# A change to a kernel

A Trainium2 kernel in raw Bass. Each change is traced through the code before it is run; then its result is given, and at the end why.

## The inputs

From the reference program:

~~~python
D_MODEL = 1024
BATCH = 1
SEQ = 512
DEPTH = 1
HEAD_DIM = 64
N_HEADS = D_MODEL // HEAD_DIM
MIX_WIDTH = N_HEADS * HEAD_DIM
N_HEADS_MOBA = N_HEADS // 4
N_HEADS_SB = N_HEADS // 4
N_HEADS_DIL = N_HEADS - N_HEADS_MOBA - N_HEADS_SB
MOBA_BLOCK = 256
MOBA_TOPK = 3
MOBA_QCHUNK = 32
SB_QBLOCK = 128
DIL_CONFIGS = ((128, 1), (512, 4), (2048, 16))
N_GROUPS = 4
EXPERTS_PER_GROUP = 4
MOE_TOPK = 2
D_EXPERT = D_MODEL // 4
NORM_EPS = 1e-6
NEG_INF = -1e30
kernel_name = "hymba_moba_stickbreak_dilated_hmoe"
_drawn_inputs = setup_inputs
def setup_inputs(seed: int = 0) -> dict:
    key = jax.random.key(seed)
    ks = jax.random.split(key, 16)
    f32 = jnp.float32
    D = D_MODEL
    def nrm(k, shape, scale):
        return jax.random.normal(k, shape, f32) * scale
    return {
        "x": nrm(ks[0], (BATCH, SEQ, D), 1.0),
        "ln1_g": 1.0 + nrm(ks[1], (DEPTH, D), 0.02),
        "w_in": nrm(ks[2], (DEPTH, D, 3 * MIX_WIDTH), D ** -0.5),
        "mix_norm_g": 1.0 + nrm(ks[3], (DEPTH, MIX_WIDTH), 0.02),
        "w_out": nrm(ks[4], (DEPTH, MIX_WIDTH, D), MIX_WIDTH ** -0.5),
        "ln2_g": 1.0 + nrm(ks[5], (DEPTH, D), 0.02),
        "w_group_router": nrm(ks[6], (DEPTH, D, N_GROUPS), D ** -0.5),
        "b_group_router": nrm(ks[7], (DEPTH, N_GROUPS), 0.01),
        "w_expert_router": nrm(ks[8], (DEPTH, N_GROUPS, D, EXPERTS_PER_GROUP), D ** -0.5),
        "b_expert_router": nrm(ks[9], (DEPTH, N_GROUPS, EXPERTS_PER_GROUP), 0.01),
        "w_gate": nrm(ks[10], (DEPTH, N_GROUPS, EXPERTS_PER_GROUP, D, D_EXPERT), D ** -0.5),
        "w_up": nrm(ks[11], (DEPTH, N_GROUPS, EXPERTS_PER_GROUP, D, D_EXPERT), D ** -0.5),
        "w_down": nrm(ks[12], (DEPTH, N_GROUPS, EXPERTS_PER_GROUP, D_EXPERT, D), D_EXPERT ** -0.5),
        "final_norm_g": 1.0 + nrm(ks[13], (D,), 0.02),
    }
def setup_inputs(seed=0):
    import zlib
    import numpy as np
    out = dict(_drawn_inputs(seed))
    spreads = {}
    factors = {'mix_norm_g': 3.708,
     'ln2_g': 3.196,
     'b_group_router': 8.0,
     'b_expert_router': 7.798,
     'final_norm_g': 2.746}
    for name, (base, spread) in spreads.items():
        noise = np.random.default_rng([zlib.crc32(name.encode()), seed]).standard_normal(out[name].shape)
        drawn = base * np.exp(spread * noise) if base else spread * noise
        out[name] = __import__('jax').numpy.asarray(drawn.astype(out[name].dtype))
    for name, factor in factors.items():
        out[name] = (out[name] * factor).astype(out[name].dtype)
    return out
~~~

## The kernel

This version passes the check below. Parts that the changes do not touch are left out, as marked.

~~~python
import concourse.bass as bass
from concourse import mybir
from contextlib import ExitStack
P = 128
SEQ, D = 512, 1024
HEADS, HD = 16, 64
TILES = SEQ // P
KC = D // P
PAIRS = HEADS // 2
SOFT_PAIRS = 6
GROUPS, PER_GROUP = 4, 4
EXPERTS = GROUPS * PER_GROUP
DE = D // 4
RC = DE // P
ROUTES = GROUPS + EXPERTS
TOPK = 2
SLOT_TURNS = SEQ // P
EPS = 1e-6
NEG = -1e30
UNITS = 2 * TILES
SETS = 4
EXPERT_TURNS = EXPERTS // SETS
WORDS = KC * 2 * DE + RC * D
COLS = SLOT_TURNS * EXPERTS
BIG = 1 << 20
SLOPES = [2.0 ** (-8.0 * (i + 1) / 4) for i in range(4)] + [2.0 ** (-8.0 * (i + 1) / 8) for i in range(8)]
MIX_GROUPS = [(0, 2), (2, 6), (6, 8)]
class Tally:
    def __init__(self, eng, sem):
        self.eng, self.sem, self.n, self.offset = eng, sem, 0, None
    def now(self):
        return self.n if self.offset is None else self.offset + self.n
    def mark(self, ins):
        ins.then_inc(self.sem, 1)
        self.n += 1
        return self.now()
    def wait(self, value=None):
        self.eng.wait_ge(self.sem, self.now() if value is None else value)
    def step(self, ins):
        self.mark(ins)
        self.wait()
    def enter(self, turn, per):
        self.first, self.per, self.offset = self.n, per, turn * per
    def leave(self, turns):
        assert self.n - self.first == self.per, (self.n - self.first, self.per)
        self.n, self.offset = self.first + turns * self.per, None
def decoder_layer(nc, x, gain1, w_qkv, gain_mix, w_out, gain2, w_route, b_route, w_expert, gain_final, out):
    F32, I32 = mybir.dt.float32, mybir.dt.int32
    U32 = mybir.dt.uint32
    ALU, ACT = mybir.AluOpType, mybir.ActivationFunctionType
    ctx = ExitStack()
    with ctx:
        def sb(name, shape, dt=F32):
            return ctx.enter_context(nc.sbuf_tensor(name, shape, dt))
        def sem(name):
            return ctx.enter_context(nc.semaphore(name))
        x_rows = sb("x_rows", [P, TILES, D])
        gain_row = sb("gain_row", [P, D])
        front = sb("front", [P, KC * SEQ + 3 * KC * P])
        hT = front[:, 0:KC * SEQ].rearrange("p (c t) -> p c t", c=KC)
        w_pair = front[:, KC * SEQ:].rearrange("p (s c m) -> p s c m", s=3, c=KC)
        set0, set1 = sb("set0", [P, WORDS]), sb("set1", [P, WORDS])
        mixer_w = sb("mixer_w", [P, PAIRS * D])
        wo = mixer_w[:, :].rearrange("p (c n) -> p c n", c=PAIRS)
        attn = sb("attn", [P, WORDS])
        sets = [set0[:, :], set1[:, :], mixer_w[:, 0:WORDS], attn[:, :]]
        o_all = sb("o_all", [P, PAIRS, SEQ])
        wide = sb("wide", [P, 2 * TILES * SEQ])
        at = [0]
        def part(region, words):
            at[0] += words
            return region[:, at[0] - words:at[0]]
# ... lines 73 to 80 left out
        SB_W = [SEQ - P * j for j in range(TILES)]
        SB_AT = [sum(SB_W[:j]) for j in range(TILES)]
        sb_n = sum(SB_W)
        soft = [wide[:, a * sb_n:(a + 1) * sb_n] for a in range(2)]
        stick = [wide[:, 2 * sb_n:3 * sb_n], attn[:, 0:sb_n]]
        h_rows = o_all[:, :, :].rearrange("p c t -> p (c t)").rearrange("p (t d) -> p t d", t=TILES)
        h2_rows = wide[:, :].rearrange("p (t d) -> p t d", t=TILES)
        h2T = front[:, 0:2 * D].rearrange("p (r c s) -> p r c s", r=2, c=KC)
        at[0] = 0
        x_slot = part(front, SETS * D).rearrange("p (r d) -> p r d", r=SETS)
        xT = part(front, 2 * D).rearrange("p (r c s) -> p r c s", r=2, c=KC)
        actT = part(front, 2 * DE).rearrange("p (r c s) -> p r c s", r=2, c=RC)
        assert at[0] <= KC * SEQ + 3 * KC * P
        y_slot = wide[:, :].rearrange("p (r d) -> p r d", r=SETS)
        o_flat = o_all[:, :, :].rearrange("p c t -> p (c t)")
        at[0] = 0
        act_t = part(o_flat, 4 * DE).rearrange("p (r f) -> p r f", r=4)
        slot_hot = part(o_flat, TOPK * TILES * P).rearrange("p (k t s) -> p k t s", k=TOPK, t=TILES)
        place_hot = part(o_flat, TOPK * TILES * COLS).rearrange("p (k t n) -> p k t n", k=TOPK, t=TILES)
        y_pairs = [set0[:, 0:2 * D], set0[:, 2 * D:4 * D], set1[:, 0:2 * D], set1[:, 2 * D:4 * D]]
        ident, ones = sb("ident", [P, P]), sb("ones", [P, P])
        neg_tri, neg_ones, before = sb("neg_tri", [P, P]), sb("neg_ones", [P, P]), sb("before", [P, P])
        slope = sb("slope", [P, 2 * SOFT_PAIRS])
# ... lines 104 to 135 left out
        dve_tick, pool_tick = sb("dve_tick", [1, UNITS]), sb("pool_tick", [1, 2 * SETS])
        fullest = sb("fullest", [1, 4])
        turns_i = sb("turns_i", [1, 2], I32)
        bank = [ctx.enter_context(nc.psum_tensor(f"bank{i}", [P, 512], F32)) for i in range(8)]
        S, T, O_BANK, PQ, PK, PV = bank[0:2], bank[2:4], bank[4], bank[5], bank[6], bank[7]
        h2_dram = nc.dram_tensor("h2_dram", [SEQ, D], F32).ap()
        y_dram = nc.dram_tensor("y_dram", [SEQ * TOPK, D], F32).ap()
        x_in, gain_in, small_in = [sem(f"x_in{t}") for t in range(TILES)], sem("gain_in"), sem("small_in")
        wqk_in, wv_in, wo_in = sem("wqk_in"), sem("wv_in"), sem("wo_in")
        expert_in = [sem(f"expert_in{b}") for b in range(SETS)]
        pool_own, act_own, dve_own, end_own, act_end = (sem(n) for n in ("pool_own", "act_own", "dve_own", "end_own", "act_end"))
        consts_ready, squares_done, gain1_used = sem("consts_ready"), sem("squares_done"), sem("gain1_used")
        iota_ready, count_ready, log_ready = sem("iota_ready"), sem("count_ready"), sem("log_ready")
        rows_ready, turned, hT_ready = sem("rows_ready"), sem("turned"), sem("hT_ready")
        q_done, k_done, v_done = sem("q_done"), sem("k_done"), sem("v_done")
        qk_ready, v_ready = sem("qk_ready"), sem("v_ready")
        score_done, biased, exp_done, normed = sem("score_done"), sem("biased"), sem("exp_done"), sem("normed")
        prob_turned, probT_ready, pv_done, o_ready = sem("prob_turned"), sem("probT_ready"), sem("pv_done"), sem("o_ready")
        z_done, abs_done, ln_done, soft_ready = sem("z_done"), sem("abs_done"), sem("ln_done"), sem("soft_ready")
# ... lines 155 to 170 left out
        def _(sp):
            for t in range(TILES):
                sp.dma_start(x_rows[:, t, :], x[t * P:(t + 1) * P, :]).then_inc(x_in[t], 16)
            sp.dma_start(gain_row[:, :], gain1.partition_broadcast(P)).then_inc(gain_in, 16)
            def load_qk(n):
                sp.dma_start(w_pair[:, 0:2, :, :], w_qkv[n, :, 0:2 * KC * P]
                             .rearrange("p (s c m) -> p s c m", s=2, c=KC)).then_inc(wqk_in, 16)
            def load_v(n):
                sp.dma_start(w_pair[:, 2, :, :], w_qkv[n, :, 2 * KC * P:3 * KC * P]
                             .rearrange("p (c m) -> p c m", c=KC)).then_inc(wv_in, 16)
            load_qk(0)
            load_v(0)
            sp.dma_start(gain_m[:, :], gain_mix).then_inc(small_in, 16)
            sp.dma_start(wr[:, :, :], w_route.rearrange("p (c n) -> p c n", c=KC)).then_inc(small_in, 16)
            sp.dma_start(br[:, :], b_route).then_inc(small_in, 16)
            sp.dma_start(wo, w_out.rearrange("p (c n) -> p c n", c=PAIRS)).then_inc(wo_in, 16)
            sp.wait_ge(rows_ready, TILES)
            sp.dma_start(gain_row[:, :], gain2.partition_broadcast(P)).then_inc(gain_in, 16)
            sp.wait_ge(k_done, 1)
            load_qk(1)
            sp.wait_ge(v_done, 1)
            load_v(1)
            for b in range(2):
                sp.dma_start(sets[b], w_expert[b]).then_inc(expert_in[b], 16)
            with sp.Fori(2, PAIRS) as n:
                sp.wait_ge(k_done, n)
                load_qk(n)
                sp.wait_ge(v_done, n)
                load_v(n)
            sp.wait_ge(mixed, TILES * 2)
            sp.dma_start(sets[2], w_expert[2]).then_inc(expert_in[2], 16)
            sp.dma_start(sets[3], w_expert[3]).then_inc(expert_in[3], 16)
            for t in range(TILES):
                sp.wait_ge(h2_ready, t + 1)
# ... lines 205 to 209 left out
            with sp.Fori(1, turns) as it:
                for b in range(SETS):
                    sp.wait_ge(y_done, it * (2 * SETS) + (2 * b + 2 - 2 * SETS))
                    sp.dma_start(sets[b], w_expert[(it % EXPERT_TURNS) * SETS + b, :, :]).then_inc(expert_in[b], 16)
            for b in range(SETS):
                sp.wait_ge(scattered[b], turns * 16)
            for t in range(TILES):
                sp.dma_start(y_pairs[t], y_dram[t * P * TOPK:(t + 1) * P * TOPK, :]
                             .rearrange("(p k) d -> p (k d)", k=TOPK)).then_inc(y_in[t], 16)
            for t in range(TILES):
                sp.wait_ge(out_ready, t + 1)
# ... lines 221 to 224 left out
        def _(pool):
            own = Tally(pool, pool_own)
            pool.memset(ident[:, :], 0.0).then_inc(pool_own, 1)
            pool.memset(neg_tri[:, :], -1.0).then_inc(pool_own, 1)
            pool.memset(before[:, :], 1.0).then_inc(pool_own, 1)
# ... lines 230 to 268 left out
            def gather(it, b):
                own.step(pool.tensor_copy(gather_at[:, b:b + 1], slot_of[:, bass.ds(it * SETS + b, 1)]))
                if not isinstance(it, int):
                    pool.tensor_tensor(pool_tick[:, b:b + 1], ones[0:1, 0:1], ones[0:1, 0:1], ALU.add)
                pool.indirect_dma_start(out=x_slot[:, b, :], out_offset=None, in_=h2_dram,
                                        in_offset=bass.IndirectOffsetOnAxis(ap=gather_at[:, b:b + 1].bitcast(U32), axis=0),
                                        bounds_check=last_token, oob_is_err=False).then_inc(gathered[b], 16)
            def scatter(it, b):
                pool.wait_ge(y0_copied, it * SETS + b + 1)
                pool.wait_ge(y1_copied, it * SETS + b + 1)
                own.step(pool.tensor_copy(scatter_at[:, b:b + 1], slot_to[:, bass.ds(it * SETS + b, 1)]))
                pool.tensor_tensor(pool_tick[:, SETS + b:SETS + b + 1], ones[0:1, 0:1], ones[0:1, 0:1], ALU.add)
                pool.indirect_dma_start(out=y_dram, out_offset=bass.IndirectOffsetOnAxis(ap=scatter_at[:, b:b + 1].bitcast(U32), axis=0),
                                        in_=y_slot[:, b, :], in_offset=None,
                                        bounds_check=last_row, oob_is_err=False).then_inc(scattered[b], 16)
# ... lines 284 to 292 left out
        def _(pe):
            pe.wait_ge(consts_ready, 1)
            pe.wait_ge(rows_ready, TILES)
            for c in range(KC):
                if c >= 2:
                    pe.wait_ge(hT_ready, c - 1)
                for t in range(TILES):
                    mm = pe.transpose(S[c % 2][:, t * P:(t + 1) * P], h_rows[:, t, c * P:(c + 1) * P], ident[:, :])
                mm.then_inc(turned, 1)
            def project_T(dst, s, done):
                for c in range(KC):
                    mm = pe.matmul(dst[:, :], w_pair[:, s, c, :], hT[:, c, :], start=(c == 0), stop=(c == KC - 1))
                mm.then_inc(done, 1)
            def project_v(n):
                pe.wait_ge(wv_in, n * 16 + 16)
                for t in range(TILES):
                    for c in range(KC):
                        mm = pe.matmul(PV[:, t * P:(t + 1) * P], hT[:, c, t * P:(t + 1) * P], w_pair[:, 2, c, :],
                                       start=(c == 0), stop=(c == KC - 1))
                mm.then_inc(v_done, 1)
            pe.wait_ge(hT_ready, KC)
            pe.wait_ge(wqk_in, 16)
            project_T(PQ, 0, q_done)
            project_T(PK, 1, k_done)
            def scores(n, u):
                a, i = divmod(u, TILES)
                w = (i + 1) * P
                if u >= 2:
                    pe.wait_ge(biased, n * UNITS + (u - 1))
                h = slice(a * HD, (a + 1) * HD)
                pe.matmul(S[u % 2][:, 0:w], qT[h, i * P:w], kT[h, 0:w], start=True, stop=True).then_inc(score_done, 1)
            def turn(n, u):
                a, i = divmod(u, TILES)
                pe.wait_ge(normed, n * UNITS + (u + 1))
                if u >= 2:
                    pe.wait_ge(probT_ready, n * UNITS + (u - 1))
                for j in range(i + 1):
                    mm = pe.transpose(T[u % 2][:, j * P:(j + 1) * P], prob[:, u % 4, j * P:(j + 1) * P], ident[:, :])
                mm.then_inc(prob_turned, 1)
            def values(n, a, src, ready):
                ready()
                pe.wait_ge(v_ready, n + 1)
                if a == 0:
                    pe.wait_ge(o_ready, n + 1)
                for j in range(TILES):
                    mm = pe.matmul(O_BANK[a * HD:(a + 1) * HD, j * P:SEQ], v_tok[:, j, a * HD:(a + 1) * HD], src(j),
                                   start=(j == 0), stop=(j == TILES - 1), skip_group_check=True)
                mm.then_inc(pv_done, 1)
            with pe.Fori(0, SOFT_PAIRS) as n:
                pe.wait_ge(qk_ready, 2 * n + 2)
                for u in range(UNITS):
                    scores(n, u)
                    if u == 1:
                        project_v(n)
                    if u >= 2:
                        turn(n, u - 2)
                    if u == 6:
                        values(n, 0, lambda j: probT[:, 0, j, j * P:SEQ],
                               lambda: pe.wait_ge(probT_ready, n * UNITS + TILES))
                pe.wait_ge(wqk_in, 16 * n + 32)
                project_T(PQ, 0, q_done)
                turn(n, UNITS - 2)
                project_T(PK, 1, k_done)
                turn(n, UNITS - 1)
                values(n, 1, lambda j: probT[:, 1, j, j * P:SEQ],
                       lambda: pe.wait_ge(probT_ready, n * UNITS + UNITS))
            Z = bank[0:4]
            def stick_z(n, a):
                g = 2 * (n - SOFT_PAIRS) + a
                h = slice(a * HD, (a + 1) * HD)
                for j in reversed(range(TILES)):
                    if g >= 1:
                        pe.wait_ge(stick_exp, (g - 1) * TILES + TILES - j)
                    pe.matmul(Z[j][:, 0:SB_W[j]], kT[h, j * P:(j + 1) * P], qT[h, j * P:SEQ], start=True, stop=False,
                              skip_group_check=True).then_inc(z_done, 1)
            def stick_tail(n, a):
                g = 2 * (n - SOFT_PAIRS) + a
                for j in reversed(range(TILES)):
                    pe.wait_ge(soft_ready, g * TILES + TILES - j)
                    for jj in reversed(range(j, TILES)):
                        mm = pe.matmul(Z[j][:, (jj - j) * P:SB_W[j]], (neg_tri if jj == j else neg_ones)[:, :],
                                       soft[a][:, SB_AT[jj]:SB_AT[jj] + SB_W[jj]], start=False, stop=(jj == j),
                                       skip_group_check=True)
                    mm.then_inc(stick_sum, 1)
            for n in range(SOFT_PAIRS, PAIRS):
                g = 2 * (n - SOFT_PAIRS)
                pe.wait_ge(qk_ready, 2 * n + 2)
                stick_z(n, 0)
                project_v(n)
                stick_tail(n, 0)
                stick_z(n, 1)
                if n + 1 < PAIRS:
                    pe.wait_ge(wqk_in, 16 * (n + 2))
                    project_T(PQ, 0, q_done)
                    project_T(PK, 1, k_done)
                for a in range(2):
                    if a == 1:
                        stick_tail(n, 1)
# ... lines 391 to 397 left out
            def turn_h2(t):
                pe.wait_ge(h2_ready, t + 1)
                for c in range(KC):
                    if c % 4 == 0 and t:
                        pe.wait_ge(h2T_ready, 2 * t - 1 + c // 4)
                    mm = pe.transpose(S[c // 4][:, (c % 4) * P:(c % 4 + 1) * P], h2_rows[:, t, c * P:(c + 1) * P], ident[:, :])
                    if c % 4 == 3:
                        mm.then_inc(turned2, 1)
            def route(t):
                o = bank[2][:, t * ROUTES:(t + 1) * ROUTES]
                pe.matmul(o, ones[0:1, :], br[:, :], start=True, stop=False)
                for c in range(KC):
                    if c % 4 == 0:
                        pe.wait_ge(h2T_ready, 2 * t + 1 + c // 4)
                    mm = pe.matmul(o, h2T[:, t % 2, c, :], wr[:, c, :], start=False, stop=(c == KC - 1))
                mm.then_inc(routed, 1)
            pe.wait_ge(wo_in, 16)
            pe.wait_ge(small_in, 48)
            pe.wait_ge(y_ready, PAIRS)
            for t in range(TILES):
                for half in range(2):
# ... lines 419 to 446 left out
            XT, GU, AT, Y = bank[0:2], bank[2:4], bank[4], bank[5:7]
            def turn_rows(it, b):
                pe.wait_ge(gathered[b], it * 16 + 16)
                for c in range(KC):
                    if c % 4 == 0 and not (isinstance(it, int) and it + b == 0):
                        pe.wait_ge(xT_ready, it * (2 * SETS) + 2 * b - 1 + c // 4)
                    mm = pe.transpose(XT[c // 4][:, (c % 4) * P:(c % 4 + 1) * P], x_slot[:, b, c * P:(c + 1) * P], ident[:, :])
                mm.then_inc(xT_done, 1)
            def gate_up(it, b, half):
                w = sets[b][:, 0:KC * 2 * DE].rearrange("p (c f) -> p c f", c=KC)
                if half == 0:
                    pe.wait_ge(expert_in[b], it * 16 + 16)
                    if not (isinstance(it, int) and b < 2):
                        pe.wait_ge(act_ready, it * SETS + b - 1)
                pe.wait_ge(xT_ready, it * (2 * SETS) + 2 * b + half + 1)
                for c in range(half * 4, half * 4 + 4):
                    mm = pe.matmul(GU[b % 2][:, :], xT[:, b % 2, c, :], w[:, c, :], start=(c == 0), stop=(c == KC - 1))
                if half:
                    mm.then_inc(gu_done, 1)
            def turn_act(it, b):
                pe.wait_ge(act_ready, it * SETS + b + 1)
                for c in range(RC):
                    mm = pe.transpose(AT[:, c * P:(c + 1) * P], act_t[:, 3, c * P:(c + 1) * P], ident[:, :])
                mm.then_inc(actT_done, 1)
            def down(it, b):
                w = sets[b][:, KC * 2 * DE:].rearrange("p (c d) -> p c d", c=RC)
                pe.wait_ge(actT_ready, it * SETS + b + 1)
                for half in range(2):
                    if not (isinstance(it, int) and it * SETS + b == 0):
                        pe.wait_ge((y0_copied, y1_copied)[half], it * SETS + b)
                    for c in range(RC):
                        mm = pe.matmul(Y[half][:, :], actT[:, b % 2, c, :], w[:, c, half * 512:(half + 1) * 512],
                                       start=(c == 0), stop=(c == RC - 1))
                    mm.then_inc(y_done, 1)
            def expert_step(it, b, first=False):
                before = (it, b - 1) if b else (it - 1, SETS - 1)
                gate_up(it, b, 0)
                if not first:
                    turn_act(*before)
                gate_up(it, b, 1)
                turn_rows(*((it, b + 1) if b + 1 < SETS else (it + 1, 0)))
                if not first:
                    down(*before)
# ... lines 490 to 501 left out
        def _(act):
            own = Tally(act, act_own)
            act.preload_act_table_set("natural_log_exp_and_others")
            def root(v, r, wait, done):
                wait()
                own.step(act.activation(r, v, ACT.Ln))
                act.activation(r, r, ACT.Exp, scale=-0.5).then_inc(done, 1)
            for t in range(TILES):
                act.wait_ge(x_in[t], 16)
                act.activation(h_rows[:, t, :], x_rows[:, t, :], ACT.Square, accum_out=ss[:, t:t + 1]).then_inc(squares_done, 1)
            root(var[:, :], rs[:, :], lambda: act.wait_ge(root_in, 1), root_ready)
            for c in range(KC):
                act.wait_ge(turned, c + 1)
                act.activation(hT[:, c, :], S[c % 2][:, :], ACT.Copy).then_inc(hT_ready, 1)
            act.wait_ge(count_ready, 1)
            act.activation(log_count[:, 1, :], count, ACT.Ln).then_inc(count_ready, 1)
            def evac_q(n):
                act.wait_ge(q_done, n + 1)
                act.activation(qT, PQ[:, :], ACT.Copy, scale=HD ** -0.5).then_inc(qk_ready, 1)
            def evac_k(n):
                act.wait_ge(k_done, n + 1)
                act.activation(kT, PK[:, :], ACT.Copy).then_inc(qk_ready, 1)
            evac_q(0)
            evac_k(0)
            def exponent(n, u):
                a, i = divmod(u, TILES)
                w = (i + 1) * P
                act.wait_ge(biased, n * UNITS + (u + 1))
                act.activation(prob[:, u % 4, 0:w], prob[:, u % 4, 0:w], ACT.Exp, bias=neg_max[:, u:u + 1], scale=-1.0,
                               accum_out=den[:, u:u + 1]).then_inc(exp_done, 1)
            def store_T(n, u):
                a, i = divmod(u, TILES)
                act.wait_ge(prob_turned, n * UNITS + (u + 1))
                act.activation(probT[:, a, 0:i + 1, i * P:(i + 1) * P],
                               T[u % 2][:, 0:(i + 1) * P].rearrange("p (j q) -> p j q", q=P), ACT.Copy).then_inc(probT_ready, 1)
            with act.Fori(0, SOFT_PAIRS) as n:
                for u in range(UNITS):
                    exponent(n, u)
                    if u >= 2:
                        store_T(n, u - 2)
                evac_q(n + 1)
                store_T(n, UNITS - 2)
                evac_k(n + 1)
                store_T(n, UNITS - 1)
            for n in range(SOFT_PAIRS, PAIRS):
                for a in range(2):
# ... lines 548 to 557 left out
                        cols = stick[a][:, SB_AT[j]:SB_AT[j] + SB_W[j]]
                        act.wait_ge(stick_sum, g * TILES + TILES - j)
                        act.activation(cols, bank[j][:, 0:SB_W[j]], ACT.Exp).then_inc(stick_exp, 1)
                    if a == 1 and n + 1 < PAIRS:
                        evac_q(n + 1)
                        evac_k(n + 1)
            for n in range(PAIRS):
                act.wait_ge(o_ready, n + 2)
                if n == 0:
                    act.wait_ge(pv_done, 2 * PAIRS)
                act.activation(probT[:, n // TILES, n % TILES, :], o_all[:, n, :], ACT.Square).then_inc(sq_ready, 1)
            for g in range(3):
                root((kT, qT, bias[:, 0, :])[g], prob[:, g, :],
                     lambda g=g: act.wait_ge(root_in, 2 + g), root_ready)
            def evac_h2T(t):
                for half in range(2):
                    act.wait_ge(turned2, 2 * t + half + 1)
                    act.activation(h2T[:, t % 2, 4 * half:4 * half + 4, :],
                                   bank[half][:, :].rearrange("p (c s) -> p c s", c=4), ACT.Copy).then_inc(h2T_ready, 1)
            for t in range(TILES):
                act.wait_ge(x1_ready, 2 * t + 2)
# ... lines 579 to 592 left out
            def evac_xT(it, b):
                act.wait_ge(xT_done, it * SETS + b + 1)
                for half in range(2):
                    act.activation(xT[:, b % 2, 4 * half:4 * half + 4, :],
                                   bank[half][:, :].rearrange("p (c s) -> p c s", c=4), ACT.Copy).then_inc(xT_ready, 1)
            def silu_exp(it, b):
                act.wait_ge(gu_done, it * SETS + b + 1)
                if not (isinstance(it, int) and it * SETS + b == 0):
                    act.wait_ge(act_ready, it * SETS + b)
                act.activation(act_t[:, 0, :], bank[2 + b % 2][:, 0:DE], ACT.Exp, scale=-1.0).then_inc(sig_ready, 1)
            def evac_actT(it, b):
                act.wait_ge(actT_done, it * SETS + b + 1)
                act.activation(actT[:, b % 2, :, :], bank[4][:, 0:DE].rearrange("p (c s) -> p c s", c=RC),
                               ACT.Copy).then_inc(actT_ready, 1)
            def evac_y0(it, b):
                act.wait_ge(y_done, it * (2 * SETS) + 2 * b + 1)
                if not isinstance(it, int):
                    act.wait_ge(scattered[b], it * 16)
                act.activation(y_slot[:, b, 0:512], bank[5][:, :], ACT.Copy).then_inc(y0_copied, 1)
            def expert_step(it, b, first=False):
                before = (it, b - 1) if b else (it - 1, SETS - 1)
                if not first:
                    evac_actT(*before)
                silu_exp(it, b)
                evac_xT(*((it, b + 1) if b + 1 < SETS else (it + 1, 0)))
                if not first:
                    evac_y0(*before)
# ... lines 620 to 628 left out
            for t in range(TILES):
                act.wait_ge(x2_ready, TOPK * (t + 1))
                act.activation(h2_rows[:, t, :], x_rows[:, t, :], ACT.Square, accum_out=ss[:, t:t + 1]).then_inc(sq2_done, 1)
                root(var[:, t:t + 1], rs[:, t:t + 1], lambda: act.wait_ge(root_in, 9 + t), root_ready)
        @block.vector
        def _(dve):
            own = Tally(dve, dve_own)
            roots = [0]
            def variance(v, total, n):
                dve.tensor_scalar(v, total, 1.0 / n, EPS, ALU.mult, ALU.add).then_inc(root_in, 1)
            def refine(v, r, tmp):
                roots[0] += 1
                dve.wait_ge(root_ready, roots[0])
                own.step(dve.tensor_tensor(tmp, r, r, ALU.mult))
                own.step(dve.tensor_tensor(tmp, tmp, v, ALU.mult))
                own.step(dve.tensor_scalar(tmp, tmp, -0.5, 1.5, ALU.mult, ALU.add))
                own.step(dve.tensor_tensor(r, r, tmp, ALU.mult))
# ... lines 646 to 650 left out
            for t in range(TILES):
                dve.scalar_tensor_tensor(out=h_rows[:, t, :], in0=x_rows[:, t, :], scalar=rs[:, t:t + 1], in1=gain_row[:, :],
                                         op0=ALU.mult, op1=ALU.mult).then_inc(rows_ready, 1)
            dve.wait_ge(iota_ready, 4 + len(SLOPES))
            own.step(dve.tensor_scalar(count, neg_dist, float(-P), None, ALU.is_ge))
            for dilation in (4, 16):
                own.step(dve.tensor_scalar(mod_i, dist_i, dilation - 1, None, ALU.bitwise_and))
                own.step(dve.scalar_tensor_tensor(out=count, in0=mod_i, scalar=0.0, in1=count, op0=ALU.is_equal, op1=ALU.add))
            own.step(dve.tensor_scalar(hits, count, 0.0, NEG, ALU.is_equal, ALU.mult))
            dve.tensor_scalar(count, count, 1.0, None, ALU.max).then_inc(count_ready, 1)
            dve.wait_ge(count_ready, 2)
            dve.tensor_tensor(log_count[:, 1, :], log_count[:, 1, :], hits, ALU.add).then_inc(log_ready, 1)
            dve.wait_ge(log_ready, 3)
            dve.sem_inc(o_ready, 1)
            def evac_v(n):
                dve.wait_ge(v_done, n + 1)
                dve.tensor_copy(v_tok[:, :, :], PV[:, :].rearrange("p (j d) -> p j d", j=TILES)).then_inc(v_ready, 1)
            def bias_scores(n, u):
                a, i = divmod(u, TILES)
                w = (i + 1) * P
                dve.wait_ge(score_done, n * UNITS + (u + 1))
                dve.memset(dve_tick[:, u:u + 1], 0.0)
                dve.tensor_tensor_reduce(out=prob[:, u % 4, 0:w], in0=S[u % 2][:, 0:w], in1=bias[:, a, SEQ - w:SEQ],
                                         scale=-1.0, scalar=3e38, op0=ALU.add, op1=ALU.min,
                                         accum_out=neg_max[:, u:u + 1]).then_inc(biased, 1)
            def normalise(n, u):
                a, i = divmod(u, TILES)
                w = (i + 1) * P
                dve.wait_ge(exp_done, n * UNITS + (u + 1))
                own.step(dve.reciprocal(rden[:, u:u + 1], den[:, u:u + 1]))
                dve.tensor_scalar(prob[:, u % 4, 0:w], prob[:, u % 4, 0:w], rden[:, u:u + 1], None, ALU.mult).then_inc(normed, 1)
            def evac_o(n):
                dve.wait_ge(pv_done, 2 * n + 2)
                if isinstance(n, int):
                    dst = o_all[:, n, :]
                else:
                    dst = o_all[:, bass.ds(n, 1), :].rearrange("p a t -> p (a t)")
                dve.tensor_copy(dst, O_BANK[:, :]).then_inc(o_ready, 1)
            with dve.Fori(0, SOFT_PAIRS) as n:
                own.enter(n, 2 + UNITS)
# ... lines 691 to 696 left out
                for u in range(UNITS):
                    bias_scores(n, u)
                    if u == 2:
                        evac_v(n)
                    if u >= 1:
                        normalise(n, u - 1)
                normalise(n, UNITS - 1)
                evac_o(n)
            own.leave(SOFT_PAIRS)
            for n in range(SOFT_PAIRS, PAIRS):
                for a in range(2):
# ... lines 708 to 713 left out
                        diag = soft[a][:, SB_AT[j]:SB_AT[j] + P]
                        dve.tensor_tensor(diag, diag, before[:, :], ALU.mult).then_inc(soft_ready, 1)
                    if a == 0:
                        evac_v(n)
                evac_o(n)
            dve.wait_ge(small_in, 48)
            for g, (lo, hi) in enumerate(MIX_GROUPS):
                v = (kT, qT, bias[:, 0, :])[g]
# ... lines 722 to 740 left out
            def best(lo):
                for t in range(lo, lo + TILES):
                    own.mark(dve.max(out=top[:, t, :], in_=pad[:, t, :]))
                own.wait()
                for t in range(lo, lo + TILES):
                    own.mark(dve.max_index(out=top_i[:, t, :], in_max=top[:, t, :], in_values=pad[:, t, :]))
                own.wait()
                own.step(dve.tensor_copy(idx_f[:, lo:lo + TILES, :], top_i[:, lo:lo + TILES, 0:2]))
# ... lines 749 to 816 left out
            def swiglu(it, b):
                gu = bank[2 + b % 2]
                dve.wait_ge(sig_ready, it * SETS + b + 1)
                own.step(dve.tensor_scalar(act_t[:, 1, :], act_t[:, 0, :], 1.0, None, ALU.add))
                own.step(dve.reciprocal(act_t[:, 1, :], act_t[:, 1, :]))
                own.step(dve.tensor_tensor(act_t[:, 2, :], gu[:, 0:DE], act_t[:, 1, :], ALU.mult))
                dve.tensor_tensor(act_t[:, 3, :], gu[:, DE:2 * DE], act_t[:, 2, :], ALU.mult).then_inc(act_ready, 1)
            def evac_y1(it, b):
                dve.wait_ge(y_done, it * (2 * SETS) + 2 * b + 2)
                if not isinstance(it, int):
                    dve.wait_ge(scattered[b], it * 16)
                dve.tensor_copy(y_slot[:, b, 512:1024], bank[6][:, :]).then_inc(y1_copied, 1)
            def expert_step(it, b, first=False):
                swiglu(it, b)
                if not first:
                    evac_y1(*((it, b - 1) if b else (it - 1, SETS - 1)))
# ... lines 833 to 857 left out
def kernel(x, ln1_g, w_in, mix_norm_g, w_out, ln2_g, w_group_router, b_group_router, w_expert_router,
# ... lines 859 to 883 left out
    args = [nc.dram_tensor(n, a.shape, mybir.dt.float32, kind="ExternalInput").ap() for n, a in arrays.items()]
    out = nc.dram_tensor("out", (SEQ, D), mybir.dt.float32, kind="ExternalOutput").ap()
# ... lines 886 to 889 left out
~~~

## The check

Each version is built for the chip and then run in the instruction-level simulator with its race detector on. The run must end, and the outputs must be finite and agree with the reference within bounds. A version can fail by a data race, a semaphore race, a deadlock, NaN or inf, wrong values, a read of memory that it has not written, or a refusal by the build. The simulator fills memory that was never written with NaN and refuses most reads of bytes that still belong to an earlier tile.

## Change 1, to the kernel above

~~~diff
--- before.py
+++ after.py
@@ -56,14 +56,10 @@
             return ctx.enter_context(nc.semaphore(name))
         x_rows = sb("x_rows", [P, TILES, D])
         gain_row = sb("gain_row", [P, D])
-        front = sb("front", [P, KC * SEQ + 3 * KC * P])
-        hT = front[:, 0:KC * SEQ].rearrange("p (c t) -> p c t", c=KC)
-        w_pair = front[:, KC * SEQ:].rearrange("p (s c m) -> p s c m", s=3, c=KC)
-        set0, set1 = sb("set0", [P, WORDS]), sb("set1", [P, WORDS])
+        set0 = sb("set0", [P, WORDS])
         mixer_w = sb("mixer_w", [P, PAIRS * D])
         wo = mixer_w[:, :].rearrange("p (c n) -> p c n", c=PAIRS)
         attn = sb("attn", [P, WORDS])
-        sets = [set0[:, :], set1[:, :], mixer_w[:, 0:WORDS], attn[:, :]]
         o_all = sb("o_all", [P, PAIRS, SEQ])
         wide = sb("wide", [P, 2 * TILES * SEQ])
         at = [0]
@@ -81,23 +77,11 @@
         SB_W = [SEQ - P * j for j in range(TILES)]
         SB_AT = [sum(SB_W[:j]) for j in range(TILES)]
         sb_n = sum(SB_W)
+        vT = sb("vT", [P, SEQ])
         soft = [wide[:, a * sb_n:(a + 1) * sb_n] for a in range(2)]
         stick = [wide[:, 2 * sb_n:3 * sb_n], attn[:, 0:sb_n]]
         h_rows = o_all[:, :, :].rearrange("p c t -> p (c t)").rearrange("p (t d) -> p t d", t=TILES)
         h2_rows = wide[:, :].rearrange("p (t d) -> p t d", t=TILES)
-        h2T = front[:, 0:2 * D].rearrange("p (r c s) -> p r c s", r=2, c=KC)
-        at[0] = 0
-        x_slot = part(front, SETS * D).rearrange("p (r d) -> p r d", r=SETS)
-        xT = part(front, 2 * D).rearrange("p (r c s) -> p r c s", r=2, c=KC)
-        actT = part(front, 2 * DE).rearrange("p (r c s) -> p r c s", r=2, c=RC)
-        assert at[0] <= KC * SEQ + 3 * KC * P
-        y_slot = wide[:, :].rearrange("p (r d) -> p r d", r=SETS)
-        o_flat = o_all[:, :, :].rearrange("p c t -> p (c t)")
-        at[0] = 0
-        act_t = part(o_flat, 4 * DE).rearrange("p (r f) -> p r f", r=4)
-        slot_hot = part(o_flat, TOPK * TILES * P).rearrange("p (k t s) -> p k t s", k=TOPK, t=TILES)
-        place_hot = part(o_flat, TOPK * TILES * COLS).rearrange("p (k t n) -> p k t n", k=TOPK, t=TILES)
-        y_pairs = [set0[:, 0:2 * D], set0[:, 2 * D:4 * D], set1[:, 0:2 * D], set1[:, 2 * D:4 * D]]
         ident, ones = sb("ident", [P, P]), sb("ones", [P, P])
         neg_tri, neg_ones, before = sb("neg_tri", [P, P]), sb("neg_ones", [P, P]), sb("before", [P, P])
         slope = sb("slope", [P, 2 * SOFT_PAIRS])
@@ -136,19 +120,47 @@
         dve_tick, pool_tick = sb("dve_tick", [1, UNITS]), sb("pool_tick", [1, 2 * SETS])
         fullest = sb("fullest", [1, 4])
         turns_i = sb("turns_i", [1, 2], I32)
+        with ExitStack() as projecting:
+            def split(name, shape):
+                return [projecting.enter_context(nc.sbuf_tensor(f"{name}_{part}", shape, mybir.dt.float32r))
+                        for part in ("high", "low")]
+            hT = split("hT", [P, KC, SEQ])
+            w_even, w_odd = split("w_even", [P, KC, P]), split("w_odd", [P, KC, P])
+            w_raw = projecting.enter_context(nc.sbuf_tensor("w_raw", [P, 2, KC, P], F32))
+        w_split = [w_even, w_odd, w_even]
+        w_whole = [w_raw[:, 0, :, :], w_raw[:, 1, :, :], w_raw[:, 0, :, :]]
+        front = sb("front", [P, KC * SEQ + 3 * KC * P])
+        set1 = sb("set1", [P, WORDS])
+        sets = [set0[:, :], set1[:, :], mixer_w[:, 0:WORDS], attn[:, :]]
+        h2T = front[:, 0:2 * D].rearrange("p (r c s) -> p r c s", r=2, c=KC)
+        at[0] = 0
+        x_slot = part(front, SETS * D).rearrange("p (r d) -> p r d", r=SETS)
+        xT = part(front, 2 * D).rearrange("p (r c s) -> p r c s", r=2, c=KC)
+        actT = part(front, 2 * DE).rearrange("p (r c s) -> p r c s", r=2, c=RC)
+        assert at[0] <= KC * SEQ + 3 * KC * P
+        y_slot = wide[:, :].rearrange("p (r d) -> p r d", r=SETS)
+        o_flat = o_all[:, :, :].rearrange("p c t -> p (c t)")
+        at[0] = 0
+        act_t = part(o_flat, 4 * DE).rearrange("p (r f) -> p r f", r=4)
+        slot_hot = part(o_flat, TOPK * TILES * P).rearrange("p (k t s) -> p k t s", k=TOPK, t=TILES)
+        place_hot = part(o_flat, TOPK * TILES * COLS).rearrange("p (k t n) -> p k t n", k=TOPK, t=TILES)
+        y_pairs = [set0[:, 0:2 * D], set0[:, 2 * D:4 * D], set1[:, 0:2 * D], set1[:, 2 * D:4 * D]]
         bank = [ctx.enter_context(nc.psum_tensor(f"bank{i}", [P, 512], F32)) for i in range(8)]
         S, T, O_BANK, PQ, PK, PV = bank[0:2], bank[2:4], bank[4], bank[5], bank[6], bank[7]
         h2_dram = nc.dram_tensor("h2_dram", [SEQ, D], F32).ap()
         y_dram = nc.dram_tensor("y_dram", [SEQ * TOPK, D], F32).ap()
         x_in, gain_in, small_in = [sem(f"x_in{t}") for t in range(TILES)], sem("gain_in"), sem("small_in")
-        wqk_in, wv_in, wo_in = sem("wqk_in"), sem("wv_in"), sem("wo_in")
+        w_in = [sem(n) for n in ("wq_in", "wk_in", "wv_in")]
+        w_high = [sem(n) for n in ("wq_high", "wk_high", "wv_high")]
+        w_low = [sem(n) for n in ("wq_low", "wk_low", "wv_low")]
+        wo_in, hT_high = sem("wo_in"), sem("hT_high")
         expert_in = [sem(f"expert_in{b}") for b in range(SETS)]
         pool_own, act_own, dve_own, end_own, act_end = (sem(n) for n in ("pool_own", "act_own", "dve_own", "end_own", "act_end"))
         consts_ready, squares_done, gain1_used = sem("consts_ready"), sem("squares_done"), sem("gain1_used")
         iota_ready, count_ready, log_ready = sem("iota_ready"), sem("count_ready"), sem("log_ready")
         rows_ready, turned, hT_ready = sem("rows_ready"), sem("turned"), sem("hT_ready")
         q_done, k_done, v_done = sem("q_done"), sem("k_done"), sem("v_done")
-        qk_ready, v_ready = sem("qk_ready"), sem("v_ready")
+        qk_ready, vT_ready, v_turned, v_ready = sem("qk_ready"), sem("vT_ready"), sem("v_turned"), sem("v_ready")
         score_done, biased, exp_done, normed = sem("score_done"), sem("biased"), sem("exp_done"), sem("normed")
         prob_turned, probT_ready, pv_done, o_ready = sem("prob_turned"), sem("probT_ready"), sem("pv_done"), sem("o_ready")
         z_done, abs_done, ln_done, soft_ready = sem("z_done"), sem("abs_done"), sem("ln_done"), sem("soft_ready")
@@ -172,31 +184,29 @@
             for t in range(TILES):
                 sp.dma_start(x_rows[:, t, :], x[t * P:(t + 1) * P, :]).then_inc(x_in[t], 16)
             sp.dma_start(gain_row[:, :], gain1.partition_broadcast(P)).then_inc(gain_in, 16)
-            def load_qk(n):
-                sp.dma_start(w_pair[:, 0:2, :, :], w_qkv[n, :, 0:2 * KC * P]
-                             .rearrange("p (s c m) -> p s c m", s=2, c=KC)).then_inc(wqk_in, 16)
-            def load_v(n):
-                sp.dma_start(w_pair[:, 2, :, :], w_qkv[n, :, 2 * KC * P:3 * KC * P]
-                             .rearrange("p (c m) -> p c m", c=KC)).then_inc(wv_in, 16)
-            load_qk(0)
-            load_v(0)
+            def load_w(n, w):
+                sp.dma_start(w_whole[w], w_qkv[n, :, w * KC * P:(w + 1) * KC * P]
+                             .rearrange("p (c m) -> p c m", c=KC)).then_inc(w_in[w], 16)
+            load_w(0, 0)
+            load_w(0, 1)
+            sp.wait_ge(w_low[0], 1)
+            load_w(0, 2)
             sp.dma_start(gain_m[:, :], gain_mix).then_inc(small_in, 16)
             sp.dma_start(wr[:, :, :], w_route.rearrange("p (c n) -> p c n", c=KC)).then_inc(small_in, 16)
             sp.dma_start(br[:, :], b_route).then_inc(small_in, 16)
             sp.dma_start(wo, w_out.rearrange("p (c n) -> p c n", c=PAIRS)).then_inc(wo_in, 16)
+            sp.dma_start(sets[0], w_expert[0]).then_inc(expert_in[0], 16)
             sp.wait_ge(rows_ready, TILES)
             sp.dma_start(gain_row[:, :], gain2.partition_broadcast(P)).then_inc(gain_in, 16)
-            sp.wait_ge(k_done, 1)
-            load_qk(1)
-            sp.wait_ge(v_done, 1)
-            load_v(1)
-            for b in range(2):
-                sp.dma_start(sets[b], w_expert[b]).then_inc(expert_in[b], 16)
-            with sp.Fori(2, PAIRS) as n:
-                sp.wait_ge(k_done, n)
-                load_qk(n)
-                sp.wait_ge(v_done, n)
-                load_v(n)
+            with sp.Fori(1, PAIRS) as n:
+                sp.wait_ge(w_low[2], n)
+                load_w(n, 0)
+                sp.wait_ge(w_low[1], n)
+                load_w(n, 1)
+                sp.wait_ge(w_low[0], n + 1)
+                load_w(n, 2)
+            sp.wait_ge(v_done, PAIRS)
+            sp.dma_start(sets[1], w_expert[1]).then_inc(expert_in[1], 16)
             sp.wait_ge(mixed, TILES * 2)
             sp.dma_start(sets[2], w_expert[2]).then_inc(expert_in[2], 16)
             sp.dma_start(sets[3], w_expert[3]).then_inc(expert_in[3], 16)
@@ -299,21 +309,22 @@
                 for t in range(TILES):
                     mm = pe.transpose(S[c % 2][:, t * P:(t + 1) * P], h_rows[:, t, c * P:(c + 1) * P], ident[:, :])
                 mm.then_inc(turned, 1)
-            def project_T(dst, s, done):
+            def project(n, w, dst, done):
+                pe.wait_ge(w_low[w], n + 1)
+                terms = ((0, 0), (1, 0), (0, 1))
                 for c in range(KC):
-                    mm = pe.matmul(dst[:, :], w_pair[:, s, c, :], hT[:, c, :], start=(c == 0), stop=(c == KC - 1))
+                    for k, (of_w, of_h) in enumerate(terms):
+                        mm = pe.matmul(dst[:, :], w_split[w][of_w][:, c, :], hT[of_h][:, c, :],
+                                       start=(c + k == 0), stop=(c == KC - 1 and k == 2))
                 mm.then_inc(done, 1)
-            def project_v(n):
-                pe.wait_ge(wv_in, n * 16 + 16)
-                for t in range(TILES):
-                    for c in range(KC):
-                        mm = pe.matmul(PV[:, t * P:(t + 1) * P], hT[:, c, t * P:(t + 1) * P], w_pair[:, 2, c, :],
-                                       start=(c == 0), stop=(c == KC - 1))
-                mm.then_inc(v_done, 1)
+            def turn_v(n):
+                pe.wait_ge(vT_ready, n + 1)
+                for j in range(TILES):
+                    mm = pe.transpose(PV[:, j * P:(j + 1) * P], vT[:, j * P:(j + 1) * P], ident[:, :])
+                mm.then_inc(v_turned, 1)
             pe.wait_ge(hT_ready, KC)
-            pe.wait_ge(wqk_in, 16)
-            project_T(PQ, 0, q_done)
-            project_T(PK, 1, k_done)
+            project(0, 0, PQ, q_done)
+            project(0, 1, PK, k_done)
             def scores(n, u):
                 a, i = divmod(u, TILES)
                 w = (i + 1) * P
@@ -343,16 +354,17 @@
                 for u in range(UNITS):
                     scores(n, u)
                     if u == 1:
-                        project_v(n)
+                        project(n, 2, PV, v_done)
+                    if u == 3:
+                        turn_v(n)
                     if u >= 2:
                         turn(n, u - 2)
                     if u == 6:
                         values(n, 0, lambda j: probT[:, 0, j, j * P:SEQ],
                                lambda: pe.wait_ge(probT_ready, n * UNITS + TILES))
-                pe.wait_ge(wqk_in, 16 * n + 32)
-                project_T(PQ, 0, q_done)
+                project(n + 1, 0, PQ, q_done)
                 turn(n, UNITS - 2)
-                project_T(PK, 1, k_done)
+                project(n + 1, 1, PK, k_done)
                 turn(n, UNITS - 1)
                 values(n, 1, lambda j: probT[:, 1, j, j * P:SEQ],
                        lambda: pe.wait_ge(probT_ready, n * UNITS + UNITS))
@@ -378,13 +390,13 @@
                 g = 2 * (n - SOFT_PAIRS)
                 pe.wait_ge(qk_ready, 2 * n + 2)
                 stick_z(n, 0)
-                project_v(n)
+                project(n, 2, PV, v_done)
                 stick_tail(n, 0)
+                turn_v(n)
                 stick_z(n, 1)
                 if n + 1 < PAIRS:
-                    pe.wait_ge(wqk_in, 16 * (n + 2))
-                    project_T(PQ, 0, q_done)
-                    project_T(PK, 1, k_done)
+                    project(n + 1, 0, PQ, q_done)
+                    project(n + 1, 1, PK, k_done)
                 for a in range(2):
                     if a == 1:
                         stick_tail(n, 1)
@@ -510,9 +522,18 @@
                 act.wait_ge(x_in[t], 16)
                 act.activation(h_rows[:, t, :], x_rows[:, t, :], ACT.Square, accum_out=ss[:, t:t + 1]).then_inc(squares_done, 1)
             root(var[:, :], rs[:, :], lambda: act.wait_ge(root_in, 1), root_ready)
+            def split_high(n, w):
+                act.wait_ge(w_in[w], n * 16 + 16)
+                if w == 2:
+                    act.wait_ge(q_done, n + 1)
+                elif not isinstance(n, int) or n:
+                    act.wait_ge((v_done, k_done)[w], n)
+                act.activation(w_split[w][0][:, :, :], w_whole[w], ACT.Copy).then_inc(w_high[w], 1)
+            split_high(0, 0)
+            split_high(0, 1)
             for c in range(KC):
                 act.wait_ge(turned, c + 1)
-                act.activation(hT[:, c, :], S[c % 2][:, :], ACT.Copy).then_inc(hT_ready, 1)
+                act.activation(hT[0][:, c, :], S[c % 2][:, :], ACT.Copy).then_inc(hT_high, 1)
             act.wait_ge(count_ready, 1)
             act.activation(log_count[:, 1, :], count, ACT.Ln).then_inc(count_ready, 1)
             def evac_q(n):
@@ -522,6 +543,7 @@
                 act.wait_ge(k_done, n + 1)
                 act.activation(kT, PK[:, :], ACT.Copy).then_inc(qk_ready, 1)
             evac_q(0)
+            split_high(0, 2)
             evac_k(0)
             def exponent(n, u):
                 a, i = divmod(u, TILES)
@@ -539,7 +561,10 @@
                     exponent(n, u)
                     if u >= 2:
                         store_T(n, u - 2)
+                    if u in (4, 5):
+                        split_high(n + 1, u - 4)
                 evac_q(n + 1)
+                split_high(n + 1, 2)
                 store_T(n, UNITS - 2)
                 evac_k(n + 1)
                 store_T(n, UNITS - 1)
@@ -558,8 +583,12 @@
                         cols = stick[a][:, SB_AT[j]:SB_AT[j] + SB_W[j]]
                         act.wait_ge(stick_sum, g * TILES + TILES - j)
                         act.activation(cols, bank[j][:, 0:SB_W[j]], ACT.Exp).then_inc(stick_exp, 1)
+                    if a == 0 and n + 1 < PAIRS:
+                        split_high(n + 1, 0)
+                        split_high(n + 1, 1)
                     if a == 1 and n + 1 < PAIRS:
                         evac_q(n + 1)
+                        split_high(n + 1, 2)
                         evac_k(n + 1)
             for n in range(PAIRS):
                 act.wait_ge(o_ready, n + 2)
@@ -651,6 +680,15 @@
             for t in range(TILES):
                 dve.scalar_tensor_tensor(out=h_rows[:, t, :], in0=x_rows[:, t, :], scalar=rs[:, t:t + 1], in1=gain_row[:, :],
                                          op0=ALU.mult, op1=ALU.mult).then_inc(rows_ready, 1)
+            def split_low(n, w):
+                high, low = w_split[w]
+                dve.wait_ge(w_high[w], n + 1)
+                dve.tensor_tensor(low[:, :, :], w_whole[w], high[:, :, :].bitcast(F32), ALU.subtract).then_inc(w_low[w], 1)
+            split_low(0, 0)
+            split_low(0, 1)
+            for c in range(KC):
+                dve.wait_ge(hT_high, c + 1)
+                dve.tensor_tensor(hT[1][:, c, :], S[c % 2][:, :], hT[0][:, c, :].bitcast(F32), ALU.subtract).then_inc(hT_ready, 1)
             dve.wait_ge(iota_ready, 4 + len(SLOPES))
             own.step(dve.tensor_scalar(count, neg_dist, float(-P), None, ALU.is_ge))
             for dilation in (4, 16):
@@ -660,10 +698,14 @@
             dve.tensor_scalar(count, count, 1.0, None, ALU.max).then_inc(count_ready, 1)
             dve.wait_ge(count_ready, 2)
             dve.tensor_tensor(log_count[:, 1, :], log_count[:, 1, :], hits, ALU.add).then_inc(log_ready, 1)
+            split_low(0, 2)
             dve.wait_ge(log_ready, 3)
             dve.sem_inc(o_ready, 1)
+            def evac_vT(n):
+                dve.wait_ge(v_done, n + 1)
+                dve.tensor_copy(vT[:, :], PV[:, :]).then_inc(vT_ready, 1)
             def evac_v(n):
-                dve.wait_ge(v_done, n + 1)
+                dve.wait_ge(v_turned, n + 1)
                 dve.tensor_copy(v_tok[:, :, :], PV[:, :].rearrange("p (j d) -> p j d", j=TILES)).then_inc(v_ready, 1)
             def bias_scores(n, u):
                 a, i = divmod(u, TILES)
@@ -697,10 +739,15 @@
                 for u in range(UNITS):
                     bias_scores(n, u)
                     if u == 2:
+                        evac_vT(n)
+                    if u == 4:
                         evac_v(n)
                     if u >= 1:
                         normalise(n, u - 1)
+                    if u in (5, 6):
+                        split_low(n + 1, u - 5)
                 normalise(n, UNITS - 1)
+                split_low(n + 1, 2)
                 evac_o(n)
             own.leave(SOFT_PAIRS)
             for n in range(SOFT_PAIRS, PAIRS):
@@ -714,7 +761,13 @@
                         diag = soft[a][:, SB_AT[j]:SB_AT[j] + P]
                         dve.tensor_tensor(diag, diag, before[:, :], ALU.mult).then_inc(soft_ready, 1)
                     if a == 0:
+                        evac_vT(n)
                         evac_v(n)
+                        if n + 1 < PAIRS:
+                            split_low(n + 1, 0)
+                            split_low(n + 1, 1)
+                if n + 1 < PAIRS:
+                    split_low(n + 1, 2)
                 evac_o(n)
             dve.wait_ge(small_in, 48)
             for g, (lo, hi) in enumerate(MIX_GROUPS):
~~~

### Trace

1. Hunks in order.
   - SBUF: `front`, `set1` and their views move below the small tensors. `vT` [P, 512] is new. `hT` high/low, `w_even`, `w_odd` (float32r pairs) and `w_raw` are allocated in `projecting`, whose bytes `front` and `set1` then reuse.
   - Semaphores: `w_in`, `w_high` and `w_low` (three each), `hT_high`, `vT_ready`, `v_turned`.
   - SP: `load_w(n, w)` replaces `load_qk`/`load_v`. `sets[0]` loads earlier, `sets[1]` after `v_done` 8.
   - PE: `project` has three matmul terms per chunk. V is projected transposed into PV, then `turn_v` turns it.
   - ACT: `split_high`, and hT high with `hT_high`.
   - DVE: `split_low`, hT low with `hT_ready`, `evac_vT`, later `evac_v`.

2. Space and overlay. `hT` takes 2·4096 words, `w_even` and `w_odd` 2·1024 each, `w_raw` 2048: 14336 words. `front` (7168) plus `set1` (6144) is 13312. Peak growth is 1024 words plus `vT` 512, which is 6 KiB. Printed tensors come to about 193 KiB of roughly 208 KiB usable; lines 73 to 80 and 104 to 135 are left out, so the total cannot be formed.

3. Do moved names still precede their use? `part` in `for part in ("high", "low")` is local to a comprehension, so the function `part` survives. `at[0] = 0` precedes each moved group. `sets`, `h2T` and `y_pairs` are defined before the engine blocks. This closes on the printed lines.

4. Can `set1` or `front` be written while projections still read? With stack reuse, `set1` covers words 7168 to 13311: the hT low tail, `w_even`, `w_odd` and the first half of `w_raw`. SP does `sp.wait_ge(v_done, PAIRS)` first. Count 8 comes from `project(7, 2, ...)`, the last projection in PE order, and matmuls complete in order. PE had waited `w_low` for every split, so the DVE and ACT reads of `w_raw` and of the high halves are over too. `front` is first used, among printed lines, by `evac_h2T`, behind PE's later `turned2`. Ordered.

5. `sets[0]` now loads before any projection. Nothing printed places another tensor in `set0` during attention; `y_pairs` uses it at the end. Lines 73 to 80 are left out and could matter, but no printed line shows a clash.

6. `w_raw` slots. Slot 0 carries q and v, slot 1 carries k. Start: q0 and k0 load, `w_low[0]` reaches 1, v0 goes to slot 0. Trip n=1: `w_low[2] >= 1` (v0 consumed) then q1; `w_low[1] >= 1` then k1; `w_low[0] >= 2` then v1. Trip 7 needs 7, 7, 8. DVE's `split_low` waits `w_high`, so each `w_low` count covers ACT's read as well. Each `w_in[w]` has one transfer in flight: the next load of that kind follows a split that waited for the last, so the warning about two DMAs sharing a semaphore does not apply.

7. `w_even`/`w_odd` reuse. `split_high(n, 0)` overwrites v of n-1 and waits `v_done >= n`. `split_high(n, 1)` overwrites k of n-1 and waits `k_done >= n`. `split_high(n, 2)` overwrites q of n and waits `q_done >= n + 1`. The tuple `(v_done, k_done)[w]` picks the right one. DVE's low write follows `w_high`, inheriting the same order. `project` waits `w_low[w] >= n + 1`, which carries both halves.

8. hT preparation on banks 0 and 1. ACT copies chunk c and raises `hT_high`; DVE waits c+1, reads the same bank, subtracts and raises `hT_ready`. PE for chunk c≥2 waits `hT_ready >= c - 1`, so both readers of chunk c-2 are done. ACT on c+1 uses the other bank, so there is no collision. DVE has one PSUM input and one SBUF input, which the Trainium skill's PSUM page allows.

9. Does startup deadlock? SP's wait on `w_low[0]` needs ACT's `split_high(0, 0)`, after `root`; the x rows and gain were issued earlier. DVE does q and k splits, then hT, then the count. ACT waits `count_ready` only after its eight hT copies, and DVE's hT needs just those. Then `evac_q(0)`, `split_high(0, 2)` (v0 is loaded by then), and DVE's `split_low(0, 2)`. No cycle.

10. Soft loop, trip n.
    - PE u=1 issues `project(n, 2, PV)`. PV's earlier reader `evac_v(n-1)` is covered by `values(n-1)` waiting `v_ready >= n`.
    - DVE u=2 copies to `vT`. PE u=3 `turn_v` waits `vT_ready`; what DVE needs before that is scores(2), already issued.
    - DVE u=4 `evac_v` waits `v_turned`; of the `normed` counts, PE needed only 1 to reach it. PE u=4's `turn` needs normed 3, from DVE u=3. PE u=6 `values` then has `v_ready`.
    - `vT` is rewritten next trip only after DVE waited `v_turned`.

11. Soft loop tail. ACT splits q and k of n+1 at u=4 and 5. DVE takes them at u=5 and 6, where ACT needs `turn(2)` and `turn(3)`, which rest on normed 3 and 4, already produced. PE `project(n+1, 0)` needs `w_low[0]` n+2 from DVE u=5. ACT `evac_q(n+1)` then `split_high(n+1, 2)` needs v of n+1, which SP loads after that same count. DVE does `normalise(7)` before `split_low(n+1, 2)`, so PE's `turn(7)` is fed and `evac_o` follows. `own.enter(n, 2 + UNITS)` still holds because the new operations do not use `own`. Trip 5 prepares pair 6, in range.

12. Stick pairs. For n=6, DVE finishes head 0's soft columns, then `evac_vT`, then `evac_v` waiting for `turn_v`, which sits after `stick_tail(6, 0)`; that needs only those soft columns. Then `split_low(7, 0)` needs ACT after the exponents of head 0, which need the `stick_sum` counts just made. PE's `project(7, 0)` follows. For head 1, DVE's `split_low(7, 2)` waits on ACT's `evac_q(7)`, itself after the head 1 exponents; PE reaches `stick_tail(6, 1)` without needing `evac_o(6)`. Pair 7 skips the next splits. PE's lines 391 to 397 and ACT's 548 to 557 are left out; nothing printed makes a cycle.

13. Arithmetic and legality. Terms are high·high, low·high, high·low; only low·low is dropped, so precision should stay near fp32 if the copy to float32r rounds. `start=(c + k == 0)` is true once. Weights as stationary and hT as moving give [m, t], and four 128-column transposes restore [t, m] as `v_tok` expects. Both matmul operands are float32r, with 512 fp32 output columns in one bank. The bitcasts keep 4-byte elements.

14. Weighing. No ordering fault was found. Remaining risk is the unseen space total and how the builder treats float32r and handles used after their stack closes. The riskiest new access is the `sets[1]` load over the projection buffers, closed by `sp.wait_ge(v_done, PAIRS)`. The forecast is a pass; failing that, a refusal by the build.

Verdict before the run: it passes the check (chance of passing: 80 in 100).

### Result

The version passed the check.

## Why change 1 passed

A near version deadlocked:

~~~text
DeadlockException: Deadlock detected!
simulate(): machine quiescent with 24 timeline(s) still parked — deadlock:
  core 0 I-1487: parked on SemWait { wait: SyncWait { sync_type: semaphore, id: 130, ant_name: Some("count_ready"), wait_mode: sem_ge_imm, wait_value: Some(1), wait_reg: None }, receive_overhead_ns: 8 }
  core 0 I-2023: parked on SemWait { wait: SyncWait { sync_type: semaphore, id: 111, ant_name: Some("wv_high"), wait_mode: sem_ge_imm, wait_value: Some(1), wait_reg: None }, receive_overhead_ns: 7 }
[cut]
~~~

From that version to this one:

~~~diff
--- before.py
+++ after.py
@@ -690,5 +690,4 @@
                 dve.wait_ge(hT_high, c + 1)
                 dve.tensor_tensor(hT[1][:, c, :], S[c % 2][:, :], hT[0][:, c, :].bitcast(F32), ALU.subtract).then_inc(hT_ready, 1)
-            split_low(0, 2)
             dve.wait_ge(iota_ready, 4 + len(SLOPES))
             own.step(dve.tensor_scalar(count, neg_dist, float(-P), None, ALU.is_ge))
@@ -700,4 +699,5 @@
             dve.wait_ge(count_ready, 2)
             dve.tensor_tensor(log_count[:, 1, :], log_count[:, 1, :], hits, ALU.add).then_inc(log_ready, 1)
+            split_low(0, 2)
             dve.wait_ge(log_ready, 3)
             dve.sem_inc(o_ready, 1)
~~~

The weakest place is the startup handover between the ACT and DVE queues. ACT runs `act.wait_ge(count_ready, 1)`, then `evac_q(0)`, then `split_high(0, 2)`, which alone gives the first increment of `wv_high`. DVE gives the first increment of `count_ready` at `dve.tensor_scalar(count, count, 1.0, None, ALU.max).then_inc(count_ready, 1)`. In the passing version `split_low(0, 2)` comes after that increment and after the `log_count` add, so ACT is released before DVE asks for `wv_high`.

The near version called `split_low(0, 2)` ahead of `dve.wait_ge(iota_ready, 4 + len(SLOPES))`. DVE then held its queue on `wv_high` and never reached the `count` work, while ACT held its queue on `count_ready` and never reached `split_high(0, 2)`.

The message shows both ends: I-1487 parked on `count_ready` at 1, and I-2023 parked on `wv_high` at 1. It names no engines. By the code the first is the ACT wait, and the second is DVE's `dve.wait_ge(w_high[w], n + 1)` with n = 0, the only printed wait on that semaphore.

The deciding rule comes from the code: each engine's waits hold back what follows in its own program, so a wait must not precede an increment that its own producer needs. The pass settles nothing about a chip.

The trace in hindsight. The forecast was right. Step 9 decided it: it put "then the count" before `split_low(0, 2)` on DVE and placed `split_high(0, 2)` after ACT's wait on `count_ready`, which is the order that the near version broke. 

The result settles the space doubt of step 2 for this build, and the float32r handles and closed-stack views of step 14. Step 13's "if the copy to float32r rounds" was a guess; the pass shows that the values agreed within bounds. Steps 2, 5 and 12 rested partly on left-out lines.

To carry over. When a split producer and consumer are added to two engine queues that already exchange a semaphore, list both queues in order and check that neither waits for the new increment before giving the one its partner needs to reach it.
